# A change to a kernel

A Trainium2 kernel in Tile for eight cores. Each change is traced through the code before it is run; then its result is given, and at the end why.

## The inputs

From the reference program:

~~~python
D_MODEL = 1024
BATCH = 1
SEQ = 256
DEPTH = 2
D_FF = 2816
CHUNK = 128
A_GROUPS = 4
A_GROUP_CH = 128
A_HALF = A_GROUPS * A_GROUP_CH
N_HEADS = 8
HEAD_DIM = 64
ATT_W = N_HEADS * HEAD_DIM
IDX_HEADS = 8
IDX_DIM = 64
TOPK_MAX = 256
Q_BLOCK = 128
ROPE_THETA = 10000.0
EPS = 1e-6
SPLIT_SIZES = (A_HALF, A_HALF, ATT_W, ATT_W, ATT_W, IDX_HEADS * IDX_DIM, IDX_DIM, IDX_HEADS, D_MODEL, D_MODEL)
SPLIT_POINTS = tuple(int(v) for v in np.cumsum(SPLIT_SIZES)[:-1])
N_IN = int(sum(SPLIT_SIZES))
kernel_name = "hybrid_gmlp_dsa_macaron"
_drawn_inputs = setup_float32
def setup_float32(seed: int = 0) -> dict:
    key = jax.random.key(0)
    ks = jax.random.split(key, 20)
    f32 = jnp.float32
    def nrm(k, shape, scale):
        return jax.random.normal(k, shape, f32) * scale
    def gain(k, shape):
        return 1.0 + 0.05 * jax.random.normal(k, shape, f32)
    return {
        "x": jax.random.normal(ks[0], (BATCH, SEQ, D_MODEL), f32),
        "ffn1_norm": gain(ks[1], (DEPTH, D_MODEL)),
        "ffn1_w_gu": nrm(ks[2], (DEPTH, D_MODEL, 2 * D_FF), D_MODEL ** -0.5),
        "ffn1_w_down": nrm(ks[3], (DEPTH, D_FF, D_MODEL), D_FF ** -0.5),
        "mix_norm": gain(ks[4], (DEPTH, D_MODEL)),
        "w_in": nrm(ks[5], (DEPTH, D_MODEL, N_IN), D_MODEL ** -0.5),
        "b_gate": nrm(ks[6], (DEPTH, 2 * D_MODEL), 0.02),
        "gmlp_ln_g": gain(ks[7], (DEPTH, A_HALF)),
        "gmlp_ln_b": nrm(ks[8], (DEPTH, A_HALF), 0.02),
        "gmlp_w_s": nrm(ks[9], (DEPTH, A_GROUPS, CHUNK, CHUNK), 0.5 * CHUNK ** -0.5),
        "gmlp_b_s": 1.0 + 0.1 * jax.random.normal(ks[10], (DEPTH, A_GROUPS, CHUNK), f32),
        "w_pa": nrm(ks[11], (DEPTH, A_HALF, D_MODEL), A_HALF ** -0.5),
        "w_pb": nrm(ks[12], (DEPTH, ATT_W, D_MODEL), ATT_W ** -0.5),
        "w_out": nrm(ks[13], (DEPTH, D_MODEL, D_MODEL), D_MODEL ** -0.5),
        "ffn2_norm": gain(ks[14], (DEPTH, D_MODEL)),
        "ffn2_w_gu": nrm(ks[15], (DEPTH, D_MODEL, 2 * D_FF), D_MODEL ** -0.5),
        "ffn2_w_down": nrm(ks[16], (DEPTH, D_FF, D_MODEL), D_FF ** -0.5),
        "final_norm": gain(ks[17], (D_MODEL,)),
    }
def setup_float32(seed=0):
    import zlib
    import numpy as np
    out = dict(_drawn_inputs(seed))
    spreads = {}
    factors = {'b_gate': 8.0, 'gmlp_ln_g': 5.261, 'gmlp_ln_b': 8.0}
    for name, (base, spread) in spreads.items():
        noise = np.random.default_rng([zlib.crc32(name.encode()), seed]).standard_normal(out[name].shape)
        drawn = base * np.exp(spread * noise) if base else spread * noise
        out[name] = __import__('jax').numpy.asarray(drawn.astype(out[name].dtype))
    for name, factor in factors.items():
        out[name] = (out[name] * factor).astype(out[name].dtype)
    return out
def setup_inputs():
    return {k: jnp.asarray(v).astype(jnp.bfloat16) for k, v in setup_float32(0).items()}
~~~

## The kernel

This version passes the check below. Parts that the changes do not touch are left out, as marked.

~~~python
from contextlib import ExitStack
import numpy as np
import ml_dtypes
from concourse import bass, mybir
BF = mybir.dt.bfloat16
F32 = mybir.dt.float32
AF = mybir.ActivationFunctionType
OP = mybir.AluOpType
AX = mybir.AxisListType
ALL = [list(range(8))]
C8 = ("core_a", "core_b", "hbm")
C4 = ("core_a", "core_b")
D, T, L, FF = 1024, 256, 2, 2816
FS = FF // 8
NEG = -1.0e30
SENT = -3.0e38
EPS = 1e-6
TINY = 2.0 ** -100
ATT = 64 ** -0.5
MT = [(0, 128), (128, 128), (256, 96)]
GC = 0.7978845608028654
GK = 0.044715
# ... lines 23 to 37 left out
def _tables():
# ... lines 39 to 59 left out
    ones = np.tile(np.array([[1.0 / D, 4.0 / D]]), (128, 1))
# ... lines 61 to 67 left out
def kernel(tc, ins, outs):
    nc = tc.nc
    PE, DVE, ACT, POOL, SP = nc.tensor, nc.vector, nc.scalar, nc.gpsimd, nc.sync
# ... lines 71 to 77 left out
    ET = mybir.EngineType
    with ExitStack() as es:
        P = es.enter_context(tc.sbuf_pool(name="persist", bufs=1))
        WP = es.enter_context(tc.sbuf_pool(name="wts", bufs=2))
        W2 = es.enter_context(tc.sbuf_pool(name="work", bufs=2))
        PS = es.enter_context(tc.psum_pool(name="ps", bufs=2))
        es.enter_context(tc.manual_schedule(engines={ET.PE, ET.DVE, ET.Activation, ET.Pool, ET.SP}))
        def dep(inst, on):
            tc.add_manual_dep(inst.ins, on.ins.name, mybir.DependencyInfo(
                mybir.DependencyClass.Sync, mybir.DependencyReason.DATA), reason="pace")
        queue = []
        key = [None]
        def enq(cost, o, i, **kw):
            queue.append((cost, o, i, kw, key[0]))
        def need(*k):
            while any(q[4] == k for q in queue):
                pump(.01)
        def pump(budget, after=None):
            while queue and budget > 0:
                c, o, i, kw, _ = queue.pop(0)
                q = SP.dma_start(o, i, **kw)
                if after is not None:
                    dep(q, after)
                budget -= c
        wgu, wd, mw = {}, {}, [{} for _ in range(L)]
        def plan_gu(f, l, parts=(0, 1), step=2):
            if (f, l) not in wgu:
                wgu[f, l] = WP.tile([128, 8, 2, FS], BF, name="wgu")
            t = wgu[f, l]
            key[0] = ("gu", f, l)
            src = ins[f"ffn{f}_w_gu"][l].rearrange("(k p) (g c) -> p k g c", p=128, g=2)
            for q in parts:
                for kh in range(0, 8, step):
                    enq(.275 * step, t[:, kh:kh + step, q, :], src[:, kh:kh + step, q, bass.ds(pid_sp * FS, FS)])
        def plan_d(f, l, parts=(0, 1, 2)):
            if (f, l) not in wd:
                wd[f, l] = WP.tile([128, 3, D], BF, name="wd")
            t = wd[f, l]
            key[0] = ("d", f, l)
            src = ins[f"ffn{f}_w_down"][l]
            for j in parts:
                o, m = MT[j]
                enq(0.75, t[0:m, j, :], src[o:o + m, :])
        def w1(l, nm, shape, dt=BF):
            t = WP.tile(shape, dt, name=nm, bufs=1)
            mw[l][nm] = t
            key[0] = (nm, l)
            return t
        def plan_qk1(l):
            wi = ins["w_in"][l].rearrange("(k p) n -> p k n", p=128)
            t = w1(l, "qk1", [128, 8, 128])
            enq(.75, t[:, :, 0:64], wi[:, :, bass.ds(pid_sp * 64 + 2560, 64)])
            enq(.75, t[:, :, 64:128], wi[:, :, 3072:3136])
        def plan_wi(l):
            wi = ins["w_in"][l].rearrange("(k p) n -> p k n", p=128)
            t = w1(l, "wi", [128, 8, 8])
            enq(.45, t[:], wi[:, :, 3136:3144])
        def plan_qk2(l):
            wi = ins["w_in"][l].rearrange("(k p) n -> p k n", p=128)
            t = w1(l, "qk2", [128, 8, 128])
            for k in (0, 4):
                enq(.37, t[:, k:k + 4, 0:64], wi[:, k:k + 4, bass.ds(pid_sp * 64 + 1024, 64)])
                enq(.37, t[:, k:k + 4, 64:128], wi[:, k:k + 4, bass.ds(pid_sp * 64 + 1536, 64)])
        def plan_vvu(l):
            wi = ins["w_in"][l].rearrange("(k p) n -> p k n", p=128)
            t = w1(l, "vvu", [128, 8, 192])
            enq(.75, t[:, :, 0:64], wi[:, :, bass.ds(pid_sp * 64 + 512, 64)])
            enq(.75, t[:, :, 64:128], wi[:, :, bass.ds(pid_sp * 64, 64)])
            enq(.75, t[:, :, 128:192], wi[:, :, bass.ds(pid_sp * 64 + 2048, 64)])
        def plan_g(l):
            wi = ins["w_in"][l].rearrange("(k p) n -> p k n", p=128)
            t = w1(l, "g", [128, 8, 2, 128])
            for j in range(2):
                for k in range(0, 8, 4):
                    enq(.75, t[:, k:k + 4, j, :], wi[:, k:k + 4, bass.ds(pid_sp * 128 + 3144 + j * 1024, 128)])
        def plan_small(l, pid=None):
            pid = pid_sp if pid is None else pid
            t = w1(l, "ws", [128, 128])
            enq(.2, t[:], ins["gmlp_w_s"][l, 0])
            t = w1(l, "bs", [128, 1])
            enq(.06, t[:], ins["gmlp_b_s"][l].rearrange("o p -> p o"), allow_slow_non_contiguous=True)
            t = w1(l, "lng", [128, 2, 64])
            enq(.1, t[:, 0, :], ins["gmlp_ln_g"][l:l + 1, :].broadcast_to([128, 64]))
            enq(.1, t[:, 1, :], ins["gmlp_ln_b"][l:l + 1, :].broadcast_to([128, 64]))
        def plan_mix3(l):
            pa = w1(l, "pa", [128, 4, 128])
            enq(.75, pa[:], ins["w_pa"][l].rearrange("(p k) n -> p k n", k=4))
            pb = w1(l, "pb", [128, 4, 128])
            enq(.75, pb[:], ins["w_pb"][l].rearrange("(k p) n -> p k n", p=128))
            wo = w1(l, "wo", [128, 8, 128])
            wos = ins["w_out"][l].rearrange("(r p) n -> p r n", p=128)
            for k in range(0, 8, 4):
                enq(.75, wo[:, k:k + 4], wos[:, k:k + 4])
        xin = P.tile([128, 2, D], BF, name="xin")
        cb = P.tile([128, cb_np.shape[1]], BF, name="cb")
# ... lines 173 to 176 left out
        g0 = P.tile([8, 128], BF, name="g0")
# ... lines 178 to 186 left out
        xown = P.tile([128, 2, 128], BF, name="xown")
        SP.dma_start(xown[:], ins["x"][0].rearrange("(c p) f -> p c f", p=128)[:, :, bass.ds(pid_sp * 128, 128)])
        gains = P.tile([128, 7], BF, name="gains")
        cf = P.tile([128, cf_np.shape[1]], F32, name="cf")
        cosT, sinT = cf[:, 0:256], cf[:, 256:512]
        identf = P.tile([128, 128], F32, name="identf")
        czb = P.tile([32, T], BF, name="czb")
# ... lines 194 to 200 left out
        def plan_bg(l, pid):
            t = w1(l, "bg", [128, 2])
            enq(.06, t[:], ins["b_gate"][l].rearrange("(j c) -> c j", j=2)[bass.ds(pid * 128, 128), :], allow_slow_non_contiguous=True)
        plan_vvu(0)
        one64 = P.tile([128, 64], BF, name="one64")
        POOL.memset(one64[:], 1.0)
        warm_t = P.tile([128, 512], BF, name="warm")
        DVE.memset(warm_t[:], 0.0)
        warm_p = PS.tile([128, 512], F32, name="w", bufs=1)
        mhalf = P.tile([128, 2], F32, name="mhalf")
        qscale = P.tile([128, 1], F32, name="qscale")
# ... lines 212 to 214 left out
        early_t = P.tile([1, 16], BF, name="early")
        DVE.memset(mhalf[:], -0.5)
        ACT.activation(early_t[:, 0:1], mhalf[0:1, 0:1], AF.Square)
        hids = [P.tile([128, 384], BF, name=f"hid{h}") for h in range(2)]
        for t in hids:
            POOL.memset(t[:, FS:384], 0.0)
        gainf = P.tile([128, 7], F32, name="gainf")
        gainh = P.tile([128, 7], F32, name="gainh")
        xT = P.tile([128, 2, 128], F32, name="xT")
        xTg = P.tile([128, 2, 128], F32, name="xTg")
        xgt = [P.tile([128, 8, 128], BF, name=f"xg{i}") for i in range(4)]
        NX = 6 * L
        ssg = [P.tile([128, 8, 1], F32, name=f"ssg{i}") for i in range(NX)]
        rst = [P.tile([128, 8, 128], BF, name=f"rs{i}") for i in range(4)]
        qx = P.tile([128, 8, 2, 16], BF, name="qx")
        qxa = P.tile([128, 8, 2, 16], BF, name="qxa")
        kag = P.tile([128, 8, T], BF, name="kag")
        vag = P.tile([128, 8, 128], BF, name="vag")
        lst = P.tile([128, 8, 4], F32, name="lst")
        uag = P.tile([128, 4, T], BF, name="uag")
        oag = [P.tile([128, 8, 2, 32], BF, name=f"oag{g}") for g in range(2)]
        zag = [P.tile([128, 8, 128], BF, name=f"zag{h}") for h in range(2)]
        shared = xgt + ssg + rst + [qx, qxa, kag, vag, lst, uag] + oag + zag
        rsq = [P.tile([128, 8, 64], BF, name=f"rsq{i}") for i in range(4)]
# ... lines 239 to 243 left out
        def bcast(dst, src, dst_tile, repeat=None, rearrange=None, sizes=None):
            s = sems.pop(0)
            inc = cc.remote_dma_broadcast_einops(dst, src, remote_sem=s, repeat=repeat, rearrange=rearrange, sizes=sizes)
            cc.wait_inc(s, inc, acquire=[dst if dst_tile is None else dst_tile[:]])
        act = ACT.activation
        cnt = [0]
        def warm(n, cols=512, after=None):
            for _ in range(n):
                i = PE.matmul(warm_p[:, 0:cols], warm_t[:, 0:128], warm_t[:, 0:cols], start=True, stop=True)
                if after is not None:
                    dep(i, after)
        def source(gi):
            o = Src()
            o.n = cnt[0]
            cnt[0] += 1
            o.x = xgt[o.n % 4]
            o.x4 = 0 if gi in (2, 3, 6) else 1
            o.sq = W2.tile([128, 128], BF, name="sq", bufs=3)
            return o
        def publish(o, h, c0, n, ps, half, gi, later=None):
            gs = gainh if half else gainf
            c = slice(c0, c0 + n)
            xb = W2.tile([128, n], BF, name=f"xb{n}", bufs=4)
            DVE.scalar_tensor_tensor(xb[:], ps[:], gs[:, gi:gi + 1], xTg[:, h, c], OP.mult, OP.add)
            bcast(o.x[:, :, c], xb[:], None, repeat="R p f -> S p R f")
            if later is None:
                update(o, h, c, ps, 0.5 if half else 1.0)
            else:
                later.append(lambda: update(o, h, c, ps, 0.5 if half else 1.0))
        def update(o, h, c, ps, coef):
            DVE.scalar_tensor_tensor(xT[:, h, c], ps[:], coef, xT[:, h, c], OP.mult, OP.add)
            act(o.sq[:, c], xT[:, h, c], AF.Square)
        def publish2(o, tag="c"):
            p1 = PS.tile([128, 1], F32, name=tag, bufs=1 if tag == "b" else 2)
            PE.matmul(p1[:], o.sq[:], onesb[:, o.x4:o.x4 + 1], start=True, stop=True)
            ss = W2.tile([128, 1], F32, name="ss", bufs=3)
            DVE.tensor_scalar(ss[:], p1[:], (4.0 if o.x4 else 1.0) * EPS / 8, None, OP.add)
            n = o.n
            bcast(ssg[n][:], ss[:], ssg[n], repeat="R p f -> S p R f")
            def ssq():
                v = W2.tile([128, 1], F32, name="v", bufs=3)
                DVE.tensor_reduce(v[:], ssg[n][:, :, 0], AX.X, OP.add)
                return v
            o.ssq = ssq
        def regain(gnext):
            act(xTg[:], xT[:], AF.Copy, scale=gainf[:, gnext:gnext + 1])
        class Src:
            pass
        def rstd(o):
            v = o.ssq()
            r = W2.tile([128, 1], F32, name="r", bufs=4)
            POOL.tensor_tensor(r[:], v[:], mhalf[:, 0:1], OP.pow)
            return r
        def rbc(r, dst, tag="c"):
            ps = PS.tile([128, 128], F32, name=tag)
            PE.matmul(ps[:], r[:].broadcast_to([128, 128]), identf, start=True, stop=True)
            act(dst, ps[:], AF.Copy)
        def ffn(f, l, S, gi, ri, final=False, pump0=0, pump1=(0, 0, 0, 0, 0), first=None, post=lambda: None, post2=None, pools=None, split1=True):
# ... lines 302 to 304 left out
            def dgr(h):
                o = st8[h]
                o.dg = W2.tile([128, 128], BF, name="dgr")
                DVE.tensor_scalar(o.dg[:], identb, o.r[:], o.r[:], OP.mult, OP.mult)
            def gmm(h):
                o = st8[h]
                o.pg = PS.tile([128, FS], F32, name="a")
                for k in range(8):
                    i = PE.matmul(o.pg[:], S[h].x[:, k, :], wg[:, k, 0, :], start=k == 0, stop=k == 7)
                    if k == 0:
                        first = i
                return first
            def umm(h, tag="b", mid=None):
                o = st8[h]
                o.pu = PS.tile([128, FS], F32, name=tag, bufs=1 if tag == "b" else 2)
                for k in range(8):
                    if mid and k == 4:
                        mid()
                    i = PE.matmul(o.pu[:], S[h].x[:, k, :], wg[:, k, 1, :], start=k == 0, stop=k == 7)
                return i
            def gate(h):
                o = st8[h]
                th = W2.tile([128, FS], BF, name="th")
                act(th[:], o.pg[:], AF.Tanh, scale=o.r[:])
                o.a = W2.tile([128, FS], F32, name="a")
                DVE.scalar_tensor_tensor(o.a[:], th[:], 1.0, o.pg[:], OP.add, OP.mult)
            def hid(h):
                o = st8[h]
                DVE.tensor_tensor(hids[h][:, 0:FS], o.pu[:], o.a[:], OP.mult)
            def tr(h, eng):
                o = st8[h]
                pt = PS.tile([128, 3, 128], F32, name="c")
                for j in range(3):
                    PE.matmul(pt[:, j, :], hids[h][:, j * 128:j * 128 + 128], o.dg[:], start=True, stop=True)
                o.hT = W2.tile([128, 3, 128], BF, name="hT")
                if eng is ACT:
                    act(o.hT[:], pt[:], AF.Copy)
                else:
                    DVE.tensor_copy(o.hT[:], pt[:])
            def down(h, q):
                o = st8[h]
                if q == 0:
                    o.st = W2.tile([128, 8, 128], BF, name="st")
                for fts, tag in (((0, 1, 2, 3), "d"),) if q == 0 else (((4, 5), "d"), ((6, 7), "c")):
                    pd = PS.tile([128, len(fts), 128], F32, name=tag)
# ... lines 350 to 360 left out
            def down_t(h, c0):
                o = st8[h]
                st = W2.tile([128, 8, 64], BF, name="stq")
                for fts, tag in (((0, 1, 2, 3), "d"), ((4, 5, 6, 7), "c")):
                    pd = PS.tile([128, 4, 64], F32, name=tag)
# ... lines 366 to 370 left out
                    else:
                        act(st[:, 4:8, :], pd[:], AF.Copy)
                rr = rsq[(ri * 2 + c0 // 64) % 4]
                bcast(rr[:], st[:], rr, rearrange="R p S f -> S p R f")
                return i
            def summ(o, h, c0, n, tag="c"):
                if h == 1 and split1:
                    rr = rsq[(ri * 2 + c0 // 64) % 4][:]
                else:
                    rr = rst[(ri * 2 + h) % 4][:, :, c0:c0 + n]
                ps = PS.tile([128, n], F32, name=tag, bufs=1 if tag == "b" else 2)
                for k in range(8):
                    o.last = PE.matmul(ps[:], identb, rr[:, k, :], start=k == 0, stop=k == 7)
                return ps
            def sum_all(o0, o1):
# ... lines 386 to 388 left out
                for f_ in late:
                    f_()
                pump(pump1[2], o0.last)
                if split1:
                    for c0 in (0, 64):
                        publish(o1, 1, c0, 64, summ(o1, 1, c0, 64, "d"), False, gi)
                else:
                    warm(3)
                    publish(o1, 1, 0, 128, summ(o1, 1, 0, 128, "d"), False, gi)
                publish2(o0)
                pump(pump1[4], o1.last)
                if post2:
                    warm(1)
            def sum_final(o0, o1):
# ... lines 403 to 405 left out
                def xb_(i):
                    h, c0 = pieces[i]
                    pss.append(summ(oo[h], h, c0, 64, "cacb"[i]))
                    xb = W2.tile([128, 64], BF, name="xb64", bufs=4)
                    DVE.scalar_tensor_tensor(xb[:], pss[i][:], gainf[:, gi:gi + 1], xTg[:, h, c0:c0 + 64], OP.mult, OP.add)
                    xbs.append(xb)
                def send(i):
                    h, c0 = pieces[i]
                    c = slice(c0, c0 + 64)
                    pt = PS.tile([128, 128], BF, name="d")
                    PE.transpose(pt[c], xbs[i][:], identb)
                    xb = W2.tile([128, 128], BF, name="xbT", bufs=4)
                    act(xb[c], pt[c], AF.Copy)
                    bcast(oo[h].x[c], xb[c], None, repeat="R p f -> S p R f")
                def up(i):
                    h, c0 = pieces[i]
                    update(oo[h], h, slice(c0, c0 + 64), pss[i], 1.0)
                xb_(0)
                xb_(1)
# ... lines 425 to 435 left out
                publish2(o1, "a")
            st8[0].r = rstd(S[0])
            i = gmm(0)
            if not first:
                publish2(S[1])
            pump(min(pump0, 2), i)
            if first:
                st8[1].r = rstd(S[1])
                gmm(1)
                pool_loads()
# ... lines 446 to 450 left out
                dgr(1)
                umm(1, "d", lambda: tr(0, ACT))
            else:
                umm(0)
                gate(0)
                dgr(0)
                regain(gi)
                i = gmm(1)
                pump(pump0 - 2, i)
                hid(0)
                st8[1].r = rstd(S[1])
                if pools:
                    pools()
# ... lines 464 to 473 left out
            i = down(0, 1)
            pump(pump1[3], i)
            i = down_t(1, 0) if split1 else down(1, 0)
            pump(pump1[0], i)
            i = down_t(1, 64) if split1 else down(1, 1)
            pump(pump1[1], i)
            post()
            if not post2:
                warm(1)
            o0, o1 = source(gi), source(gi)
            if final:
                sum_final(o0, o1)
            else:
                sum_all(o0, o1)
            return [o0, o1]
        def swap_w(l):
            m = mw[l]
            m["qk1s"] = WP.tile([128, 8, 128], BF, name="qk1s", bufs=1)
            sw = m["qk1s"][:].rearrange("p k (b h c) -> p (k b) h c", b=2, h=2)
            so = m["qk1"][:].rearrange("p k (b h c) -> p (k b) h c", b=2, h=2)
            for q in range(2):
                DVE.tensor_copy(sw[:, :, q, :], so[:, :, 1 - q, :])
        def setup(l, part):
            m = mw[l]
            if part == 0:
                wm = W2.tile([128, 128], BF, name="wm")
                m["wm"] = wm
                m["rs"] = W2.tile([128, 1], F32, name="rs")
                DVE.scalar_tensor_tensor(wm[:], m["ws"][:], 1.0, trilb, OP.mult, OP.mult, accum_out=m["rs"][:])
            if part == 1:
                rs = m["rs"]
                DVE.tensor_scalar(rs[:], rs[:], 0.5, None, OP.mult)
                m["bsf"] = W2.tile([128, 1], F32, name="bsf")
                DVE.tensor_scalar(m["bsf"][:], m["bs"][:], 0.5, None, OP.mult)
            if part == 2:
                m["gf"] = WP.tile([128, 64], F32, name="gf", bufs=1)
                DVE.tensor_scalar(m["gf"][:], m["lng"][:, 0, :], 0.5, None, OP.mult)
            if part == 3:
                m["bt"] = WP.tile([128, 64], F32, name="bt", bufs=1)
                DVE.tensor_scalar(m["bt"][:], m["lng"][:, 1, :], m["rs"][:], m["bsf"][:], OP.mult, OP.add)
        def setup2(l):
            m = mw[l]
            pw = PS.tile([128, 128], BF, name="c")
            PE.transpose(pw[:], m["wm"][:], identb)
            m["wsT"] = WP.tile([128, 128], BF, name="wsT", bufs=1)
            act(m["wsT"][:], pw[:], AF.Copy)
        def mixer(l, S, gi, pumps):
            m = mw[l]
            R1 = W2.tile([128, 2, 128], BF, name="R1", bufs=1)
            KF = W2.tile([128, 2, 128], F32, name="KF", bufs=1)
            KN = W2.tile([128, 2, 128], BF, name="KN", bufs=1)
            QK = W2.tile([128, 2, 128], BF, name="QK", bufs=1)
            rb = W2.tile([128, 2, 128], F32, name="rb", bufs=1)
            hown = W2.tile([128, 8, 4, 2, 16], BF, name="hown", bufs=1)
            vt = W2.tile([128, 2, 64], BF, name="vt", bufs=1)
            ls = W2.tile([128, 2, 2], F32, name="ls", bufs=1)
            gx, gx2, yy = (W2.tile([128, 2, 128], F32, name=n_, bufs=1) for n_ in ("gx", "gx2", "yy"))
            G1 = W2.tile([128, 2, 64], F32, name="G1", bufs=1)
            B1 = W2.tile([128, 2, 64], BF, name="B1", bufs=1)
            r = [None] * 2
            def mm8(w, h, tag="a", mid=None):
                pa = PS.tile([128, 128], F32, name=tag, bufs=1 if tag == "b" else 2)
                ii = []
                for k in range(8):
                    if mid and k == 6:
                        mid()
                    ii.append(PE.matmul(pa[:], w[:, k, :], S[h].x[:, k, :], start=k == 0, stop=k == 7))
                return pa, ii
            def cs(tab, h):
                return tab[:, h * 128:h * 128 + 128]
            def rope_mul(pa, tab, h, nm, scale=None):
                t = W2.tile([128, 128], F32, name=nm)
                if scale is not None:
                    DVE.scalar_tensor_tensor(t[:], pa[:], scale[:], cs(tab, h), OP.mult, OP.mult)
                else:
                    DVE.tensor_tensor(t[:], pa[:], cs(tab, h), OP.mult)
                return t
            def perm(xs, tag="b"):
                pb = PS.tile([128, 128], F32, name=tag, bufs=1 if tag == "b" else 2)
                PE.matmul(pb[:], permb, xs[:], start=True, stop=True)
                return pb
            def own(h):
                act(hown[:, :, :, h, :], S[h].x[:, :, bass.ds(pid_a[0] * 16, 16)].unsqueeze(2).broadcast_to([128, 8, 4, 16]), AF.Copy)
            need("qk1", l)
            need("wi", l)
            need("qk2", l)
            pa0, ii = mm8(m["qk1"], 0, mid=lambda: publish2(S[1]))
            pb0, ii = mm8(m["qk1s"], 0, "b")
            pump(pumps[0], ii[0])
            t1 = rope_mul(pa0, cosT, 0, "t1")
            r[0] = rstd(S[0])
            t2 = rope_mul(pb0, sinT, 0, "t2")
            r[1] = rstd(S[1])
            DVE.tensor_tensor(R1[0:64, 0, :], t1[0:64], t2[0:64], OP.add)
            DVE.tensor_tensor(KF[64:128, 0, :], t1[64:128], t2[64:128], OP.add)
            own(0)
            pa1, _ = mm8(m["qk1"], 1)
            pb1, _ = mm8(m["qk1s"], 1, "b")
            t1 = rope_mul(pa1, cosT, 1, "t1")
            own(1)
            t2 = rope_mul(pb1, sinT, 1, "t2")
            i = DVE.tensor_tensor(R1[0:64, 1, :], t1[0:64], t2[0:64], OP.add)
            bcast(qx[64:128], R1[0:64].rearrange("p c (s q) -> p c s q", s=8), qx, rearrange="R p c S q -> S p R c q")
            pump(pumps[1], i)
            need("vvu", l)
            DVE.tensor_tensor(KF[64:128, 1, :], t1[64:128], t2[64:128], OP.add)
            for nm in ("ws", "bs", "lng"):
                need(nm, l)
            rbc(r[0], rb[:, 0, :])
            DVE.tensor_tensor(KN[64:128, 0, :], KF[64:128, 0, :], rb[64:128, 0, :], OP.mult)
            pwi = PS.tile([128, 8], F32, name="c")
            for k in range(8):
                PE.matmul(pwi[:], hown[:, k].rearrange("p g c q -> p (g c q)"), m["wi"][:, k, :], start=k == 0, stop=k == 7)
            rbc(r[1], rb[:, 1, :], "d")
            Wg = W2.tile([128, 2, 32], BF, name="Wg", bufs=1)
            wcol = W2.tile([128, 2], F32, name="wcol", bufs=1)
            for g in range(2):
                jk = W2.tile([128, 8], F32, name="jk")
                DVE.scalar_tensor_tensor(jk[:], pwi[:], 1.0, sel[:, g, :], OP.mult, OP.mult, accum_out=wcol[:, g:g + 1])
            DVE.tensor_tensor(KN[64:128, 1, :], KF[64:128, 1, :], rb[64:128, 1, :], OP.mult)
            xs, ta, tb, pq = [], [], [], []
            def qk2(h):
                pq.append(mm8(m["qk2"], h, "d")[0])
            def xs_(h):
                x_ = W2.tile([128, 128], BF, name="xs")
                act(x_[:], pq[h][:], AF.Copy, scale=qscale[:])
                xs.append(x_)
            qk2(0)
            for g in range(2):
                act(Wg[:, g, :], delta32, AF.Copy, scale=wcol[:, g:g + 1])
            xs_(0)
            pss = PS.tile([64, 128], F32, name="c")
            for h in range(2):
                PE.matmul(pss[h * 32:h * 32 + 32, :], identb[0:32, 0:32], czb[:, h * 128:h * 128 + 128], start=True, stop=False, skip_group_check=True)
            def ta_(h):
                t = W2.tile([128, 128], F32, name="ta")
                POOL.tensor_tensor(t[:], xs[h][:], cs(cosT, h), OP.mult)
                ta.append(t)
            ta_(0)
            setup(l, 0)
            kif = KN[64:128].rearrange("p c t -> p (c t)")
            qf = qx[64:128].rearrange("p r c q -> p (r c q)")
            def vvu(h, ks, pv=None):
                if pv is None:
                    pv = PS.tile([128, 192], F32, name="d")
                for k in ks:
                    PE.matmul(pv[:], S[h].x[:, k, :], m["vvu"][:, k, :], start=k == 0, stop=k == 7)
                return pv
            rl = W2.tile([128, 2, T], BF, name="rl", bufs=1)
            psc = []
            for g in range(2):
                p_ = PS.tile([128, T], F32, name="a")
                PE.matmul(p_[:], qf[:, g * 128:g * 128 + 128], kif, start=True, stop=True)
                psc.append(p_)
            act(rl[:, 0, :], psc[0][:], AF.Relu)
            DVE.tensor_scalar(rl[:, 1, :], psc[1][:], 0.0, None, OP.max)
# ... lines 630 to 633 left out
            for g in range(2):
                for h in range(2):
                    PE.matmul(pss[h * 32:h * 32 + 32, :], Wg[:, g, :], rl[:, g, h * 128:h * 128 + 128], start=False, stop=g == 1, skip_group_check=True)
            pbA = perm(xs[0])
            ta_(1)
            pvs = [vvu(0, range(4))]
            pbB = perm(xs[1], "c")
            vvu(0, range(4, 8), pvs[0])
            score = pss
            work = W2.tile([64, 128], F32, name="wk", bufs=1)
            SL = W2.tile([64, 64], F32, name="SL", bufs=1)
            SW = W2.tile([64, 64], F32, name="SW", bufs=1)
            SX = W2.tile([64, 64], F32, name="SX", bufs=1)
            th_ = W2.tile([64, 1], F32, name="th_", bufs=1)
            def rope1(h):
                if h == 0:
                    tb.append(rope_mul(pbA, sinT, 0, "tb"))
                else:
                    tb.append(rope_mul(pbB, sinT, 1, "tb"))
            def qk_send():
                for h in range(2):
                    POOL.tensor_tensor(ta[h][:], ta[h][:], tb[h][:], OP.add)
                    POOL.tensor_tensor(QK[:, h, :], ta[h][:], rb[:, h, :], OP.mult)
                bcast(qxa[64:128], QK[0:64].rearrange("p c (s q) -> p c s q", s=8), qxa, rearrange="R p c S q -> S p R c q")
                bcast(kag[64:128], QK[64:128].rearrange("p c t -> p (c t)"), kag, repeat="R p f -> S p R f")
            def v_send():
                for h in range(2):
                    act(vt[:, h, :], pvs[h][:, 128:192], AF.Copy, scale=r[h][:])
                bcast(vag[:], vt[:].rearrange("p c d -> p (c d)"), vag, repeat="R p f -> S p R f")
            tg = []
            def gate_mm(j):
                need("g", l)
                p_ = PS.tile([128, 2, 128], F32, name="a")
                for h in range(2):
                    for k in range(8):
                        PE.matmul(p_[:, h, :], m["g"][:, k, j, :], S[h].x[:, k, :], start=k == 0, stop=k == 7)
                return p_
            def gate_ev(j):
                gs = W2.tile([128, 2, 128], F32, name="gs")
                act(gs[:], pgs[j][:], AF.Copy)
                th = W2.tile([128, 2, 128], F32, name=f"tg{j}", bufs=1)
                tg.append((gs, th))
            def gate_mul(j):
                POOL.tensor_tensor(tg[j][0][:], tg[j][0][:], rb[:], OP.mult)
            def gate_tanh(j):
                act(tg[j][1][:], tg[j][0][:], AF.Tanh, scale=0.5, bias=m["bgf"][:, j:j + 1])
            def gelu1():
                DVE.scalar_tensor_tensor(gx2[:], gx2[:], 1.0 / GK, gx[:], OP.add, OP.mult)
                act(gx2[:], gx2[:], AF.Tanh, scale=GC * GK)
            def gelu2():
                jk = W2.tile([128, 64], F32, name="jk2")
                for h in range(2):
                    DVE.scalar_tensor_tensor(yy[:, h, 0:64], gx2[:, h, 0:64], 1.0, gx[:, h, 0:64], OP.add, OP.mult, accum_out=ls[:, h, 0:1])
                    act(jk[:], yy[:, h, 0:64], AF.Square, scale=512 ** -0.5, accum_out=ls[:, h, 1:2])
            def stat_send():
                bcast(lst[:], ls[:].rearrange("p h c -> p (h c)"), lst, repeat="R p f -> S p R f")
            def gelu3():
                DVE.scalar_tensor_tensor(yy[:, :, 64:128], gx2[:, :, 64:128], 1.0, gx[:, :, 64:128], OP.add, OP.mult)
            def ub_pre():
                POOL.tensor_tensor(G1[:], yy[:, :, 64:128], m["gf"][:].unsqueeze(1).broadcast_to([128, 2, 64]), OP.mult)
                POOL.tensor_tensor(B1[:], yy[:, :, 64:128], m["bt"][:].unsqueeze(1).broadcast_to([128, 2, 64]), OP.mult)
            st4 = W2.tile([128, 4], F32, name="st4")
            st42 = st4[:].rearrange("p (h c) -> p h c", h=2)
            m2 = W2.tile([128, 2], F32, name="m2")
            nmu = W2.tile([128, 2], F32, name="nmu")
            lr = W2.tile([128, 2], F32, name="lr")
            nb = W2.tile([128, 2], F32, name="nb")
            uT = W2.tile([64, 2, 128], BF, name="uT", bufs=1)
            vf = W2.tile([128, 2, 64], BF, name="vf", bufs=1)
            def ln1():
                DVE.tensor_reduce(st4[:], lst[:].rearrange("p r c -> p c r"), AX.X, OP.add)
            def ln2():
                DVE.scalar_tensor_tensor(m2[:], st42[:, :, 0], -1.0 / 512 ** 2, st42[:, :, 0], OP.mult, OP.mult)
            def ln3():
                DVE.scalar_tensor_tensor(m2[:], m2[:], 4 * EPS, st42[:, :, 1], OP.add, OP.add)
            def ln4():
                DVE.tensor_scalar(m2[:], m2[:], 4 * EPS, None, OP.max)
                POOL.tensor_tensor(lr[:], m2[:], mhalf[:], OP.pow)
            def ln5():
                DVE.tensor_scalar(nmu[:], st42[:, :, 0], -1.0 / 512, None, OP.mult)
                POOL.tensor_tensor(nb[:], nmu[:], lr[:], OP.mult)
            def vf_(h):
                if h == 0:
                    act(vf[:, h, :], yy[:, h, 0:64], AF.Identity, scale=lr[:, h:h + 1], bias=nb[:, h:h + 1])
                else:
                    DVE.tensor_scalar(vf[:, h, :], yy[:, h, 0:64], lr[:, h:h + 1], nb[:, h:h + 1], OP.mult, OP.add)
                pm = PS.tile([128, 64], F32, name="a")
                PE.matmul(pm[:], m["wsT"][:], vf[:, h, :], start=True, stop=True)
                ubs.append(pm)
            ubs = []
            def uag_send():
                bcast(uag[:], uT[:].rearrange("p h t -> p (h t)"), uag, repeat="R (q k) f -> S (R q) k f", sizes={"q": 16})
            def causal():
                for g in range(2):
                    PE.matmul(psA[g][:], nrepb[0:32], czb[:], start=False, stop=False, skip_group_check=True)
            psA = [None, None]
            def heads(g):
                psA[g] = PS.tile([128, T], F32, name="d")
                for j in range(4):
                    h8 = g * 4 + j
                    PE.matmul(psA[g][j * 32:j * 32 + 32, :], qxa[64:128, h8].rearrange("p c q -> p (c q)"), kag[64:128, h8, :],
                              start=True, stop=False, skip_group_check=True)
            def gx_ev(h):
                act(gx[:, h, :], pvs[h][:, 0:128], AF.Copy, scale=r[h][:])
                act(gx2[:, h, :], pvs[h][:, 0:128], AF.Square, scale=r[h][:])
            pgs = []
            fill = {
                0: [lambda: rope1(0), lambda: gx_ev(0), lambda: pvs.append(vvu(1, range(8))), lambda: gx_ev(1), lambda: pgs.append(gate_mm(0))],
                1: [lambda: rope1(1), qk_send],
                5: [gelu1, lambda: gate_ev(0)],
                7: [gelu2, stat_send, v_send, lambda: gate_mul(0), lambda: setup2(l), lambda: pgs.append(gate_mm(1)), lambda: gate_ev(1)],
                9: [gelu3, ub_pre],
                10: [lambda: heads(0), lambda: heads(1), causal, lambda: warm(2)],
                11: [ln1],
                12: [ln2],
                13: [ln3],
# ... lines 750 to 752 left out
            def exch(c0, c1, fn):
                for h in range(2):
                    fn(SW[h * 32:h * 32 + 32, c0:c1], SL[32 - h * 32:64 - h * 32, c0:c1])
            def act_copy(o, i):
                act(o, i, AF.Copy)
            src = score
            for it in range(8):
                m8 = SL[:, it * 8:it * 8 + 8]
                i = DVE.max(m8, src[:])
                pump(pumps[2][it], i)
                for f_ in fill.get(step, ()):
                    f_()
# ... lines 765 to 777 left out
            m["bgf"] = WP.tile([128, 2], F32, name="bgf", bufs=1)
            POOL.tensor_scalar(m["bgf"][:], m["bg"][:], 0.5, None, OP.mult)
            ln5()
            gate_mul(1)
            DVE.tensor_tensor(SX[:], SL[:], SW[:, ::-1], OP.max)
            DVE.tensor_reduce(th_[:], SX[:], AX.X, OP.min)
            mkb = W2.tile([64, 128], BF, name="mkb", bufs=1)
            DVE.tensor_scalar(mkb[:], score[:], th_[:], NEG, OP.is_lt, OP.mult)
            for g in range(2):
                for h in range(2):
                    PE.matmul(psA[g][:, h * 128:h * 128 + 128], (nrepb, nrep2b)[h][0:64], mkb[:], start=False, stop=h == 1, skip_group_check=True)
            for g in range(2):
                vf_(g)
            warm(2)
            prs, pTs, pts, smes, pus, sms = [], [], [], [], [], []
            def soft(g):
                mn = W2.tile([128, 1], F32, name="mn")
                DVE.tensor_reduce(mn[:], psA[g][:], AX.X, OP.min)
                pr = W2.tile([128, T], BF, name="pr")
                sme = W2.tile([128, 1], F32, name="sme")
                act(pr[:], psA[g][:], AF.Exp, scale=-1.0, bias=mn[:], accum_out=sme[:])
                prs.append(pr)
                smes.append(sme)
            def ptr(g):
                pt = PS.tile([128, 2, 128], F32, name="a")
                for j in range(2):
                    PE.matmul(pt[:, j, :], prs[g][:, j * 128:j * 128 + 128], identb, start=True, stop=True)
                pts.append(pt)
                pTs.append(W2.tile([128, 2, 128], BF, name="pT"))
            def uf_(g):
                uf = W2.tile([128, 64], BF, name="uf")
                DVE.tensor_tensor(uf[:], ubs[g][:], G1[:, g, :], OP.mult)
                ubs[g] = uf
            def recip(g):
                pc = PS.tile([128, 2, 32], F32, name="bc"[g], bufs=1 + g)
                for a in range(2):
                    PE.matmul(pc[a * 64:a * 64 + 64], rcs[g][:].broadcast_to([128, 64]), identf.rearrange("p (b a q) -> p a b q", a=2, q=32)[:, a], start=True, stop=True, skip_group_check=True)
                sm = W2.tile([128, 2, 32], F32, name="sm")
                act(sm[:], pc[:], AF.Copy)
                sms.append(sm)
            for g in range(2):
                pu = PS.tile([64, 128], F32, name="c")
                PE.matmul(pu[:], B1[:, g, :], identb, start=True, stop=False)
                pus.append(pu)
            soft(0)
            uf_(0)
# ... lines 824 to 826 left out
            for g in range(2):
                rcs.append(W2.tile([128, 1], F32, name="rc"))
            DVE.reciprocal(rcs[0][:], smes[0][:])
            for g in range(2):
                PE.matmul(pus[g][:], ubs[g][:], identb, start=False, stop=True)
            ptr(0)
            for g in range(2):
                DVE.tensor_copy(uT[:, g, :], pus[g][:])
            uag_send()
            act(pTs[0][:], pts[0][:], AF.Copy)
            DVE.reciprocal(rcs[1][:], smes[1][:])
            recip(0)
            ptr(1)
            DVE.tensor_copy(pTs[1][:], pts[1][:])
            for g in range(2):
                if g == 1:
                    recip(1)
                po = PS.tile([128, 2, 32], F32, name="d")
                for j in range(4):
                    for kb in range(2):
                        PE.matmul(po[j % 2 * 64:j % 2 * 64 + 64, j // 2, :], vag[:, g * 4 + j, kb * 64:kb * 64 + 64], pTs[g][:, kb, j * 32:j * 32 + 32], start=kb == 0, stop=kb == 1, skip_group_check=True)
                ob = W2.tile([128, 2, 32], BF, name="ob")
                i = DVE.tensor_tensor(ob[:], po[:], sms[g][:], OP.mult)
                bcast(oag[g][:].rearrange("p r h q -> p r (h q)"), ob[:].rearrange("p h q -> p (h q)"), oag[g], repeat="R p f -> S p R f")
            pump(pumps[3], i)
            gate_tanh(0)
            gate_tanh(1)
# ... lines 854 to 858 left out
            for h in range(2):
                py = PS.tile([128, 128], F32, name="c")
                for k in range(4):
                    PE.matmul(py[:], m["pa"][:, k, :], uag[:, k, h * 128:h * 128 + 128], start=k == 0, stop=k == 3)
                za = W2.tile([128, 128], F32, name="za")
                DVE.scalar_tensor_tensor(za[:], tg[0][1][:, h, :], 1.0, py[:], OP.add, OP.mult)
                zas.append(za)
            pys = [PS.tile([128, 8, 16], F32, name="a") for h in range(2)]
            for g in range(2):
# ... lines 868 to 872 left out
            def zb_(h, c0, n):
                zb = W2.tile([128, n], F32, name=f"zb{n}")
                DVE.scalar_tensor_tensor(zb[:], tg[1][1][:, h, c0:c0 + n], 1.0, pys[h][:].rearrange("p r q -> p (r q)")[:, c0:c0 + n], OP.add, OP.mult)
                zbs.append(zb)
            def z_(h, c0, n, zb):
                z = W2.tile([128, n], BF, name=f"z{n}")
                DVE.tensor_tensor(z[:], zb[:], zas[h][:, c0:c0 + n], OP.add)
                bcast(zag[h][:, :, c0:c0 + n], z[:], None, repeat="R p f -> S p R f")
            zb_(*parts[0])
# ... lines 882 to 888 left out
            for h, c0, n in parts:
                po = PS.tile([128, n], F32, name="a")
                for k in range(8):
                    PE.matmul(po[:], m["wo"][:, k, :], zag[h][:, k, c0:c0 + n], start=k == 0, stop=k == 7)
                publish(res[h], h, c0, n, po, True, gi)
            publish2(res[0])
            warm(2)
            return res
        warm(6)
        pgm = PS.tile([128, 8], BF, name="b", bufs=1)
        PE.transpose(pgm[:], g0[:], identb[0:8, 0:8])
        g0f = P.tile([128, 8], F32, name="g0f")
        DVE.tensor_copy(g0f[:], pgm[:])
        S0 = []
        for h in range(2):
# ... lines 904 to 906 left out
            ss0 = P.tile([128, 1], F32, name=f"ss0_{h}")
            S0.append((o, xt, ss0))
        def load_x(h):
            o, xt, ss0 = S0[h]
            pts = []
            for k0, n, tag in ((0, 4, "d"), (4, 2, "c"), (6, 2, "a")):
                pt = PS.tile([128, n, 128], BF, name=tag)
                for j in range(n):
                    k = k0 + j
                    PE.transpose(pt[:, j, :], xin[:, h, k * 128:k * 128 + 128], identb)
                pts.append(pt)
            for k0, n, pt in ((0, 4, pts[0]), (6, 2, pts[2])):
                DVE.tensor_tensor(xt[:, k0:k0 + n, :], pt[:], g0f[:, k0:k0 + n].unsqueeze(2).broadcast_to([128, n, 128]), OP.mult)
            for j in range(2):
                act(xt[:, 4 + j, :], pts[1][:, j, :], AF.Copy, scale=g0f[:, 4 + j:5 + j])
        def sq_x(h):
            o, xt, ss0 = S0[h]
            jk = W2.tile([128, D], BF, name="jkx", bufs=1)
            act(jk[:], xin[:, h, :], AF.Square, scale=2.0 * D ** -0.5, accum_out=ss0[:])
            DVE.tensor_scalar(ss0[:], ss0[:], 4 * EPS, None, OP.add)
            o.ssq = lambda: ss0
        load_x(0)
        POOL.tensor_copy(identf[:], identb)
        load_x(1)
        sq_x(0)
        sq_x(1)
        def pool_small(l):
            keep = list(queue)
            queue.clear()
            plan_small(l, pid_p)
            if l:
                plan_bg(l, pid_p)
            while queue:
                c, o, i, kw, _ = queue.pop(0)
                POOL.dma_start(o, i, **kw)
            queue.extend(keep)
        def pool_loads():
            for j, nm in ((2, "mix_norm"), (4, "ffn2_norm")):
                POOL.dma_start(gains[:, j:j + 2], ins[nm].rearrange("l p -> p l"), allow_slow_non_contiguous=True)
            POOL.dma_start(gains[:, 1:2], ins["ffn1_norm"][1:2, bass.ds(pid_p * 128, 128)].rearrange("l p -> p l"), allow_slow_non_contiguous=True)
            POOL.dma_start(gains[:, 6:7], ins["final_norm"].rearrange("(p o) -> p o", o=1), allow_slow_non_contiguous=True)
            pool_small(0)
        def own_x():
            for h in range(2):
                pt = PS.tile([128, 128], BF, name="a")
                PE.transpose(pt[:], xown[:, h, :], identb)
                act(xT[:, h, :], pt[:], AF.Copy)
        def own_gain():
            DVE.tensor_copy(gainf[:, 1:7], gains[:, 1:7])
            DVE.tensor_scalar(gainh[:, 1:7], gainf[:, 1:7], 0.5, None, OP.mult)
            regain(2)
            pid_a.append(ACT.partition_id())
            act(early_t[:], warm_t[0:1, bass.ds(pid_a[0] * 16, 16)], AF.Copy)
        S = [s[0] for s in S0]
        plan_g(0)
        plan_bg(0, pid_sp)
        for l in range(L):
            last = l == L - 1
            g2 = 6 if last else 1
            S = ffn(1, l, S, 2 + l, 2 * l, pump0=(0, 6.2)[l], pump1=((0, 0, 0, .3, 2.6), (0, 0, 0, 0, 0))[l], post=lambda: (own_gain() if l == 0 else None, swap_w(l)), post2=True,
                    first=own_x if l == 0 else None)
            if l == 0:
                plan_mix3(l)
            plan_gu(2, l)
            plan_d(2, l)
            if l == 0:
                plan_gu(1, l + 1)
            S = mixer(l, S, 4 + l, ((0, 3.6, (1.4, 0, 0, 0, 0, 2.2, 1.6, 0), 1), (1.4, 2.9, (1.4, 0, 0, 0, 0, 2.2, 1.6, 0), 1))[l])
            if not last:
                plan_d(1, l + 1)
                plan_qk1(l + 1)
                plan_wi(l + 1)
                plan_qk2(l + 1)
                plan_vvu(l + 1)
                plan_g(l + 1)
                plan_mix3(l + 1)
            S = ffn(2, l, S, g2, 2 * l + 1, final=last, pump0=6, pump1=(0, 0, .7, 0, 0) if l == 0 else (0, 0, 0, 0, 0), pools=(lambda: pool_small(l + 1)) if l == 0 else None, split1=last)
        r0 = rstd(S[0])
        ot = [W2.tile([128, D], BF, name="ot", bufs=2) for _ in range(2)]
        xo = [S[h].x[:].rearrange("p r f -> p (r f)") for h in range(2)]
        def fin(h, r_):
            rows = slice(h * 128, h * 128 + 128)
            for c in (slice(0, 384), slice(384, 768)):
                DVE.tensor_scalar(ot[h][:, c], xo[h][:, c], r_[:], None, OP.mult)
                SP.dma_start(out[0, rows, c], ot[h][:, c])
            act(ot[h][:, 768:], xo[h][:, 768:], AF.Copy, scale=r_[:])
            ACT.dma_start(out[0, rows, 768:], ot[h][:, 768:])
        fin(0, r0)
        fin(1, rstd(S[1]))
~~~

## The check

Each version is built for the chip and then run in the instruction-level simulator with its race detector on. The run must end, and the outputs must be finite and agree with the reference within bounds. A version can fail by a data race, a semaphore race, a deadlock, NaN or inf, wrong values, a read of memory that it has not written, or a refusal by the build. The simulator fills memory that was never written with NaN and refuses most reads of bytes that still belong to an earlier tile. Tile gives a tile its slot at its first write; tiles of one tag take their slots in the order in which the code first writes them, while other ready work may be reordered; a deadlock over slots is found when the kernel is built.

## Change 1, to the kernel above

~~~diff
--- before.py
+++ after.py
@@ -558,13 +558,16 @@
             need("wi", l)
             need("qk2", l)
             pa0, ii = mm8(m["qk1"], 0, mid=lambda: publish2(S[1]))
+            if l == 0:
+                pump(pumps[0], ii[0])
             pb0, ii = mm8(m["qk1s"], 0, "b")
-            pump(pumps[0], ii[0])
+            if l:
+                pump(pumps[0], ii[0])
+            r[0] = rstd(S[0])
             t1 = rope_mul(pa0, cosT, 0, "t1")
-            r[0] = rstd(S[0])
             t2 = rope_mul(pb0, sinT, 0, "t2")
+            DVE.tensor_tensor(R1[0:64, 0, :], t1[0:64], t2[0:64], OP.add)
             r[1] = rstd(S[1])
-            DVE.tensor_tensor(R1[0:64, 0, :], t1[0:64], t2[0:64], OP.add)
             DVE.tensor_tensor(KF[64:128, 0, :], t1[64:128], t2[64:128], OP.add)
             own(0)
             pa1, _ = mm8(m["qk1"], 1)
@@ -585,6 +588,11 @@
             for k in range(8):
                 PE.matmul(pwi[:], hown[:, k].rearrange("p g c q -> p (g c q)"), m["wi"][:, k, :], start=k == 0, stop=k == 7)
             rbc(r[1], rb[:, 1, :], "d")
+            cr = W2.tile([128, 2, 128], F32, name="cr", bufs=1)
+            sr = W2.tile([128, 2, 128], F32, name="sr", bufs=1)
+            for h in range(2):
+                for t_, tab in ((cr, cosT), (sr, sinT)):
+                    POOL.tensor_tensor(t_[:, h], cs(tab, h), rb[:, h, :], OP.mult)
             Wg = W2.tile([128, 2, 32], BF, name="Wg", bufs=1)
             wcol = W2.tile([128, 2], F32, name="wcol", bufs=1)
             for g in range(2):
@@ -607,18 +615,20 @@
                 PE.matmul(pss[h * 32:h * 32 + 32, :], identb[0:32, 0:32], czb[:, h * 128:h * 128 + 128], start=True, stop=False, skip_group_check=True)
             def ta_(h):
                 t = W2.tile([128, 128], F32, name="ta")
-                POOL.tensor_tensor(t[:], xs[h][:], cs(cosT, h), OP.mult)
+                POOL.tensor_tensor(t[:], xs[h][:], cr[:, h], OP.mult)
                 ta.append(t)
             ta_(0)
             setup(l, 0)
             kif = KN[64:128].rearrange("p c t -> p (c t)")
             qf = qx[64:128].rearrange("p r c q -> p (r c q)")
-            def vvu(h, ks, pv=None):
+            def vvu(h, ks, pv=None, c=slice(0, 128)):
                 if pv is None:
                     pv = PS.tile([128, 192], F32, name="d")
                 for k in ks:
-                    PE.matmul(pv[:], S[h].x[:, k, :], m["vvu"][:, k, :], start=k == 0, stop=k == 7)
+                    PE.matmul(pv[:, c], S[h].x[:, k, :], m["vvu"][:, k, c], start=k == 0, stop=k == 7)
                 return pv
+            def val(h):
+                vvu(h, range(8), pvs[h], slice(128, 192))
             rl = W2.tile([128, 2, T], BF, name="rl", bufs=1)
             psc = []
             for g in range(2):
@@ -646,14 +656,14 @@
             SX = W2.tile([64, 64], F32, name="SX", bufs=1)
             th_ = W2.tile([64, 1], F32, name="th_", bufs=1)
             def rope1(h):
-                if h == 0:
-                    tb.append(rope_mul(pbA, sinT, 0, "tb"))
-                else:
-                    tb.append(rope_mul(pbB, sinT, 1, "tb"))
+                pc = W2.tile([128, 128], F32, name="pcp")
+                act(pc[:], (pbA, pbB)[h][:], AF.Copy)
+                t = W2.tile([128, 128], F32, name="tb")
+                POOL.tensor_tensor(t[:], pc[:], sr[:, h], OP.mult)
+                tb.append(t)
             def qk_send():
                 for h in range(2):
-                    POOL.tensor_tensor(ta[h][:], ta[h][:], tb[h][:], OP.add)
-                    POOL.tensor_tensor(QK[:, h, :], ta[h][:], rb[:, h, :], OP.mult)
+                    POOL.tensor_tensor(QK[:, h, :], ta[h][:], tb[h][:], OP.add)
                 bcast(qxa[64:128], QK[0:64].rearrange("p c (s q) -> p c s q", s=8), qxa, rearrange="R p c S q -> S p R c q")
                 bcast(kag[64:128], QK[64:128].rearrange("p c t -> p (c t)"), kag, repeat="R p f -> S p R f")
             def v_send():
@@ -678,7 +688,7 @@
             def gate_tanh(j):
                 act(tg[j][1][:], tg[j][0][:], AF.Tanh, scale=0.5, bias=m["bgf"][:, j:j + 1])
             def gelu1():
-                DVE.scalar_tensor_tensor(gx2[:], gx2[:], 1.0 / GK, gx[:], OP.add, OP.mult)
+                POOL.scalar_tensor_tensor(gx2[:], gx2[:], 1.0 / GK, gx[:], OP.add, OP.mult)
                 act(gx2[:], gx2[:], AF.Tanh, scale=GC * GK)
             def gelu2():
                 jk = W2.tile([128, 64], F32, name="jk2")
@@ -738,9 +748,8 @@
                 act(gx2[:, h, :], pvs[h][:, 0:128], AF.Square, scale=r[h][:])
             pgs = []
             fill = {
-                0: [lambda: rope1(0), lambda: gx_ev(0), lambda: pvs.append(vvu(1, range(8))), lambda: gx_ev(1), lambda: pgs.append(gate_mm(0))],
-                1: [lambda: rope1(1), qk_send],
-                5: [gelu1, lambda: gate_ev(0)],
+                0: [lambda: rope1(0), lambda: rope1(1), qk_send, lambda: gx_ev(0), lambda: pvs.append(vvu(1, range(8))), lambda: gx_ev(1), gelu1, lambda: val(0), lambda: val(1), lambda: pgs.append(gate_mm(0))],
+                5: [lambda: gate_ev(0)],
                 7: [gelu2, stat_send, v_send, lambda: gate_mul(0), lambda: setup2(l), lambda: pgs.append(gate_mm(1)), lambda: gate_ev(1)],
                 9: [gelu3, ub_pre],
                 10: [lambda: heads(0), lambda: heads(1), causal, lambda: warm(2)],
@@ -963,7 +972,7 @@
         for l in range(L):
             last = l == L - 1
             g2 = 6 if last else 1
-            S = ffn(1, l, S, 2 + l, 2 * l, pump0=(0, 6.2)[l], pump1=((0, 0, 0, .3, 2.6), (0, 0, 0, 0, 0))[l], post=lambda: (own_gain() if l == 0 else None, swap_w(l)), post2=True,
+            S = ffn(1, l, S, 2 + l, 2 * l, pump0=(0, 6.2)[l], pump1=((0, 0, 0, .3, .7), (0, 0, 0, 0, 0))[l], post=lambda: (own_gain() if l == 0 else None, swap_w(l)), post2=True,
                     first=own_x if l == 0 else None)
             if l == 0:
                 plan_mix3(l)
@@ -971,7 +980,7 @@
             plan_d(2, l)
             if l == 0:
                 plan_gu(1, l + 1)
-            S = mixer(l, S, 4 + l, ((0, 3.6, (1.4, 0, 0, 0, 0, 2.2, 1.6, 0), 1), (1.4, 2.9, (1.4, 0, 0, 0, 0, 2.2, 1.6, 0), 1))[l])
+            S = mixer(l, S, 4 + l, ((1.8, 3.6, (1.4, 0, 0, 0, 0, 2.2, 1.6, 0), 1), (1.4, 2.9, (1.4, 0, 0, 0, 0, 2.2, 1.6, 0), 1))[l])
             if not last:
                 plan_d(1, l + 1)
                 plan_qk1(l + 1)
~~~

### Trace

**1. The diff, hunk by hunk.**
- Mixer start: for `l == 0`, `pump(pumps[0], ii[0])` moves ahead of `pb0`. `rstd(S[0])` moves ahead of `t1`, and `rstd(S[1])` goes behind the `R1` add. Tags `r`, `v`, `t1`, `t2`; queues SP, DVE, POOL.
- New SBUF tiles `cr` and `sr`, [128,2,128] F32, bufs=1, filled by four POOL products of the tables and `rb`.
- `ta_` multiplies by `cr`. `vvu` gains columns `c`, default 0:128. `val(h)` does columns 128:192 of the same PSUM tile, tag `d`.
- `rope1` becomes an ACT copy of `pbA`/`pbB` to a new tag `pcp`, then a POOL product with `sr` into `tb`. `qk_send` loses one product.
- `gelu1`: the first operation moves from DVE to POOL.
- `fill`: entry 1 disappears; `rope1(1)`, `qk_send`, `gelu1`, `val(0)`, `val(1)` go to step 0.
- Pump budgets at layer 0: last of `pump1` 2.6 to .7, and `pumps[0]` 0 to 1.8.

**2. Moved `rstd`.** `rstd(S[0])` issues a DVE reduce of `ssg[n]` and a POOL `pow`. Could DVE now block on something that needs a later DVE instruction? `S[0]`'s `publish2` was issued by the preceding `ffn` (in `sum_all`, `publish2(o0)`), so every core has sent it earlier. `rstd(S[1])` needs `publish2(S[1])`, whose DVE `tensor_scalar` was placed by `mid` inside the first `mm8`, ahead of both. The `pow` reads `v` under a Tile wait. The allocation order in `r` (bufs 4) and `v` (bufs 3) is unchanged: S[0], then S[1]. No cycle.

**3. Pumps.** Does a weight lose its load before its read? The queue is FIFO, and `need` empties it through the named key. With items of .75, the old 2.6 pops four (2.6, 1.85, 1.1, .35, then −.4). The new .7 pops one (−.05), and 1.8 pops three (1.8, 1.05, .3, then −.45): four again. Cheaper items would alter the count but not the order. `need("qk1")`, `need("wi")`, `need("qk2")` precede the matmuls, `need("vvu", l)` precedes `vvu`, and `need("g", l)` stands in `gate_mm`.

`bg` has no printed `need`. It sits directly behind `g`. At worst, vvu (2.25), g (3.0) and bg (.06) remain, 5.31 in all. Budgets 1.8 + 3.6 + 1.4 exceed that by iteration 0 of the selection loop, and `m["bgf"]` is computed after the loop. So `bg` is written before its read. The dependency on `pa0`'s first matmul points backward, since that matmul is already issued.

**4. `cr` and `sr`.** Who writes `rb` before POOL reads it? `rbc(r[0], rb[:, 0, :])` and `rbc(r[1], rb[:, 1, :], "d")` both stand above the new loop, so both halves are written in program order, by ACT. `cs(cosT, h)` is cf columns 0..127 for h=0 and 128..255 for h=1; `sinT` likewise. Everything is F32 in SBUF, all 128 partitions, legal for POOL. At layer 1 the single slot of `cr` waits for layer 0's `ta_(1)`, and that of `sr` for `rope1(1)`, both long issued. Space grows by 1024 + 1024 + 2·512 = 3072 bytes per partition; the total cannot be formed from the printed part.

**5. Values of Q and K.** Old: `QK = (xs·cos + perm·sin)·rb`. New: `xs·(cos·rb) + perm·(sin·rb)`. `rb` depends on the token, the free index, and is the same for all features, so the two agree apart from fp32 rounding. The final add writes bf16, as the product did. The indexer path (`R1`, `KN`, `Wg`) does not read `cr` or `sr`, so selection is untouched.

**6. `rope1` and PSUM.** POOL may not read PSUM. The new POOL operands are `pc` and `sr`, both SBUF; the PSUM read is `act(pc[:], (pbA, pbB)[h][:], AF.Copy)`, on ACT, which may. `pbA` (tag b) and `pbB` (tag c) come from `perm` before the loop. `pss` holds the other c slot until `mkb`; `setup2`'s `pw` at step 7 needs `pbB`'s slot, freed by the step 0 copy. `pcp` and `tb` have two slots for two tiles.

**7. The split value matmul.** Does the `start` of `val(0)` destroy the gMLP columns? Run `d` slots: `rbc(r[1])` 0, `pq[0]` 1, `pq[1]` 0 (its call is in lines 630 to 633, left out; `perm(xs[1])` implies it), `pvs[0]` 1, `pvs[1]` 0. `vvu(0, range(4))` writes columns 0:128 with start at k=0; `vvu(0, range(4, 8), pvs[0])` stops at k=7. `pbB` in between lies in another bank. Only later does `val(0)` issue start at k=0 for 128:192.

The Trainium skill's PSUM page says such a start clears the bits of the whole bank but not the data; the first group is complete, so nothing accumulates onto 0:128 again. Within `val`, k=0 overwrites and sets the bits of its 64 columns, and k=1..7 add. The moving operand `m["vvu"][:, k, c]` is [128,64] and the output [128,64], so shapes fit.

**8. Bank collision in that tile.** `gx_ev(0)` on ACT reads `pvs[0][:, 0:128]` twice while `val(0)` on PE is to write 128:192 of the same bank. The columns are disjoint, yet such a pair is an error in hardware. Does anything order them? Tile tracks PSUM dependencies by bank within a tensor and serializes two engines there, and in code order `gx_ev(0)` precedes `val(0)`. PE therefore waits for ACT. Likewise `gx_ev(1)` precedes `val(1)`.

Does that wait close a cycle? PE runs vvu(1), val(0), val(1), gate_mm(0). ACT runs pc, pc, gx_ev(0), gx_ev(1), Tanh. `gx_ev(1)` needs only vvu(1), ahead of both `val` calls. No loop.

**9. `v_send`.** It reads `pvs[h][:, 128:192]` at step 7; both `val` calls write all of that at step 0. `heads` takes the two `d` slots at step 10, after `v_send`'s reads. `pvs` is bound before `val` is first called.

**10. `gelu1` on POOL.** `gx` and `gx2` are SBUF F32, complete for both h after `gx_ev(1)`. The elementwise in-place form keeps each core on its own partitions, so the stale read between Q7 cores cannot occur. The skill does not list this operation for GpSimd by name, nor forbid it; its two inputs are SBUF tensors. That remains a small doubt about the builder. ACT's Tanh waits for POOL, whose preceding work (tb, QK, the broadcast) needs only earlier ACT copies. `gelu2` at step 7 finds `gx2` finished.

**11. Earlier `qk_send`.** Could a peer still read layer 0's `qxa` or `kag` while layer 1 writes them? Layer 1 `S` data arrives only after every core has sent work that depends on its layer 0 attention. One selection step earlier does not cross that. Each `bcast` still pops its own semaphore, and the number of calls is unchanged. Nothing printed makes a send depend on a later receive.

**12. `fill` without key 1.** `fill.get(step, ())` returns an empty tuple. Lines 765 to 777 are left out and unchanged.

**13. Weighing.** No step led to a failure. The riskiest new access is PE's write to columns 128:192 beside ACT's read of 0:128 in one bank; the code order `gx_ev(h)` before `val(h)`, with bank-level dependencies, closes it, and the cleared bits leave finished data alone. What remains is the builder's acceptance of `POOL.scalar_tensor_tensor` and the unformed space total. The forecast is a pass.

Verdict before the run: it passes the check (chance of passing: 86 in 100).

### Result

The version was refused by the build.

~~~text
ValueError: I-746: Engine Pool is invalid for TensorScalarPtr instruction. Must be DVE. A scalar_tensor_tensor runs only on the Vector engine (DVE), and the compiler refuses the program. Use nc.vector.scalar_tensor_tensor
~~~

## Trying a fix

Step 10 left open whether the builder takes a two-input scalar_tensor_tensor on POOL; the message settles it: engine Pool is invalid, and this instruction runs only on DVE. The one printed line that asks for it is the first of `gelu1`, `POOL.scalar_tensor_tensor(gx2[:], gx2[:], 1.0 / GK, gx[:], OP.add, OP.mult)`, which the change moved over from DVE. Every other printed scalar_tensor_tensor is issued on DVE. A repair has to compute (gx2 + 1/GK) * gx with instructions that POOL takes. The kernel already issues `POOL.tensor_scalar` for `bgf` and `POOL.tensor_tensor` for `G1`, so an add followed by a product does it. Naming DVE again would also build, but would undo the move off DVE that the change set out to make.

~~~diff
--- before.py
+++ after.py
@@ -689,5 +689,6 @@
                 act(tg[j][1][:], tg[j][0][:], AF.Tanh, scale=0.5, bias=m["bgf"][:, j:j + 1])
             def gelu1():
-                POOL.scalar_tensor_tensor(gx2[:], gx2[:], 1.0 / GK, gx[:], OP.add, OP.mult)
+                POOL.tensor_scalar(gx2[:], gx2[:], 1.0 / GK, None, OP.add)
+                POOL.tensor_tensor(gx2[:], gx2[:], gx[:], OP.mult)
                 act(gx2[:], gx2[:], AF.Tanh, scale=GC * GK)
             def gelu2():
~~~

Both new instructions have forms that POOL already runs here, on F32 tiles in SBUF. They need no new tile, and each in-place element stays on its own partition; Tile orders the product behind the add and the Tanh behind the product. The value is the same up to fp32 rounding. The refusal came before the run, so it may hide a space shortage from the 3072 added bytes or a fault of order in step 0; both look unlikely. Chance of passing: 87 in 100.

The patched version passed the check.

The run confirms that the build takes the add and the product on POOL, and that nothing hidden behind the refusal fails, neither space nor the order of step 0; the patched version was not run on a chip. The patch cures the fault and keeps all of the change. It gives up only the single instruction, for two. DVE at the same place was the other choice.

## Why change 1 failed

The rule comes from the message, and engine and instruction alone decide: order, slots, shapes and data play no part. Before the change these lines were protected by naming DVE. The other Pool operations that the change adds or alters, the `cr`/`sr` products and those in `ta_`, `rope1` and `qk_send`, are `POOL.tensor_tensor`, and they stand unchanged in the patched version.

On a chip. The build refuses this version, so no program exists and nothing reaches a chip.

The trace in hindsight. Step 10 stood at the fault and let it through. It treated the lack of a ban as permission. Operand space, dtype and the split over Q7 cores were checked. The existence of the instruction on that engine was left as "a small doubt about the builder", and step 13 carried it on at 86.

The printed code gave a strong hint before the run. Every other `scalar_tensor_tensor` is issued by DVE, while the Pool compute calls printed before the change are `memset`, `tensor_copy`, `tensor_tensor` and one `tensor_scalar`. The Trainium skill's Vector engine page also names `scalar_tensor_tensor` in a compiler check on that engine's instructions. Neither proves the rule, but together they made this the riskiest line, ahead of the PSUM bank that step 13 chose.

The recounted pump budgets hold, and the order of `val` after `gx_ev` stands in the patched version too.

To carry over. When a change moves an instruction to another engine, check that this exact instruction exists there, not only that its operands are reachable; `scalar_tensor_tensor` is for DVE alone. If the only evidence is that nothing forbids it, leave the question open and lower the forecast.
